# A change to a kernel

A Trainium2 kernel in raw Bass. Each change is traced through the code before it is run; then its result is given, and at the end why.

## The inputs

From the reference program:

~~~python
D_MODEL = 1024
BATCH = 1
SEQ = 512
DEPTH = 1
CHUNK = 64
D_RNN = 1024
RNN_BLOCKS = 16
RNN_BLOCK_DIM = D_RNN // RNN_BLOCKS
CONV_WIDTH = 4
LRU_C = 8.0
N_HEADS = 16
N_KV_HEADS = 4
HEAD_DIM = 64
D_ATTN = N_HEADS * HEAD_DIM
D_KV = N_KV_HEADS * HEAD_DIM
IDX_HEADS = 8
IDX_DIM = 64
TOPK_MAX = 256
D_FF = 4 * D_MODEL
N_BRANCHES = 2
EPS = 1e-6
SPLITS = (D_RNN, D_RNN, D_ATTN, D_KV, D_KV, IDX_HEADS * IDX_DIM, IDX_DIM, IDX_HEADS, N_BRANCHES * D_MODEL)
D_IN = D_RNN + D_RNN + D_ATTN + D_KV + D_KV + IDX_HEADS * IDX_DIM + IDX_DIM + IDX_HEADS + N_BRANCHES * D_MODEL
MEM_LEN = 256
GLA_HEADS = 4
GLA_DK = 64
GLA_DV = 128
GLA_RANK = 16
GLA_TAU = 16.0
GLA_CHUNK = 64
SWA_HEADS = 8
SWA_KV_HEADS = 2
SWA_DH = 64
WINDOW = 128
REL_BUCKETS = 32
REL_MAX_DIST = 128
CROSS_HEADS = 4
CROSS_DH = D_MODEL // CROSS_HEADS
D_FF_2 = 2816
CONV_WIDTH_2 = 3
GLA_KW = GLA_HEADS * GLA_DK
GLA_VW = GLA_HEADS * GLA_DV
SWA_QW = SWA_HEADS * SWA_DH
SWA_KVW = SWA_KV_HEADS * SWA_DH
def setup_inputs(seed=0):
    out = dict(first_inputs(seed))
    for name, value in second_inputs(seed + 1).items():
        if name != "x":
            out[name + "_2"] = value
    return out
def setup_inputs(seed=0):
    import zlib
    import numpy as np
    out = dict(_drawn_inputs(seed))
    spreads = {}
    factors = {'norm1_w': 3.591,
     'rg_ba': 8.0,
     'rg_bx': 8.0,
     'q_norm_w': 8.0,
     'k_norm_w': 8.0,
     'idx_k_norm_w': 6.307,
     'gate_b': 8.0,
     'norm2_w': 2.814,
     'norm_mix_2': 4.761,
     'b_alpha_2': 3.636,
     'gla_gain_2': 8.0,
     'sinks_2': 45.048,
     'norm_cross_2': 8.0,
     'norm_mem_2': 8.0,
     'norm_ffn_2': 15.76,
     'conv_b_2': 32.405,
     'norm_final_2': 8.076}
    for name, (base, spread) in spreads.items():
        noise = np.random.default_rng([zlib.crc32(name.encode()), seed]).standard_normal(out[name].shape)
        drawn = base * np.exp(spread * noise) if base else spread * noise
        out[name] = __import__('jax').numpy.asarray(drawn.astype(out[name].dtype))
    for name, factor in factors.items():
        out[name] = (out[name] * factor).astype(out[name].dtype)
    return out
~~~

## The kernel

This version passes the check below. Parts that the changes do not touch are left out, as marked.

~~~python
from contextlib import ExitStack
import numpy as np
import concourse.bass as bass
from concourse import mybir
F32 = mybir.dt.float32
F32R = mybir.dt.float32r
BF16 = mybir.dt.bfloat16
I32 = mybir.dt.int32
ALU = mybir.AluOpType
ACT = mybir.ActivationFunctionType
AX = mybir.AxisListType.X
ds = bass.ds
P = 128
T = 512
D = 1024
KT = D // P
QT = T // P
MEM = 256
EPS = 1e-6
SLOTS = 4
PIECES = 4
J_IK = 0
J_IQ = 1
J_K = 5
J_Q = 7
J_RNN = 15
J_V = 31
J_G0 = 33
J_MIX = 34
J_G1 = 49
J_OA = 57
J_OUT = 65
J_FF = 73
J_IN2 = 137
J_OUT2 = 156
J_QC = 164
J_MEM = 172
J_OC = 188
J_FF2 = 196
FF2_GROUPS = (8, 8, 6)
J_END = J_FF2 + 2 * sum(FF2_GROUPS) + 8 * len(FF2_GROUPS)
assert J_END % SLOTS == 0
VEC = {}
NVEC = 0
# ... lines 45 to 50 left out
UNSEEN = -2.0e38
TAKEN = -3.0e38
TOP_K = 128
Y_ATT = 9
ATT_FIRST = ((3, 0), (3, 1), (2, 0), (2, 1), (0, 0), (0, 1))
ATT_LAST = ((1, 0), (1, 1))
ATT_ORDER = ATT_FIRST + ATT_LAST
MASKED = -1.0e30
GELU_A = 0.7978845608028654
GELU_B = 0.044715
GELU_ROOT = (GELU_A * GELU_B) ** 0.5
class Steps:
    def __init__(self, eng, sem):
        self.eng, self.sem, self.n, self.more = eng, sem, 0, 0
    def did(self, ins):
        ins.then_inc(self.sem, 1)
        self.n += 1
    def wait(self):
        self.eng.wait_ge(self.sem, self.more + self.n)
    def enter(self, i, per):
        self.more = self.more + i * per
        return self.n
    def leave(self, began, count, per, more):
        assert self.n - began == per, (self.n - began, per)
        self.n, self.more = began + per * count, more
def heads_of_tile(t):
    return (t, 4 + t) if t < 4 else (4 + t, 8 + t)
def build(nc, w_all, x_t, mem_t, vecs, consts, rg_w, consts2, row_table, out):
    with ExitStack() as ctx:
        def sb(name, shape, dt=F32):
            return ctx.enter_context(nc.sbuf_tensor(name, shape, dt))
        def sem(name):
            return ctx.enter_context(nc.semaphore(name))
# ... lines 84 to 108 left out
        def tiles(i, n=1):
            return arena[:, i:i + n, :]
        def flat(ap):
            return ap.rearrange("p a b -> p (a b)")
# ... lines 113 to 129 left out
        PAD = 8
# ... lines 131 to 173 left out
        job_ps = [ctx.enter_context(nc.psum_tensor(f"job{i}", [P, T], F32)) for i in range(2)]
        s_ps = [ctx.enter_context(nc.psum_tensor(f"score{i}", [P, T], F32)) for i in range(3)]
        t_ps = [ctx.enter_context(nc.psum_tensor(f"turn{i}", [P, T], F32)) for i in range(2)]
        o_ps = ctx.enter_context(nc.psum_tensor("o", [P, T], F32))
        rnn_ps = ((s_ps[0], s_ps[1]), (s_ps[2], o_ps))
        def score_of(qt, h):
            ps, c = (((s_ps[0], 3 * P), (s_ps[1], 3 * P)), ((s_ps[2], 0), (t_ps[0], 0)),
                     ((s_ps[0], 0), (s_ps[1], 0)), ((t_ps[0], 0), (t_ps[1], 0)))[qt][h]
            return ps[:, c:c + P * (qt + 1)]
        turned = ((t_ps[0], t_ps[1]), (s_ps[0], s_ps[1]), (s_ps[2], t_ps[0]))
        def bank(k):
            return s_ps[k - 2] if 2 <= k < 5 else job_ps[k % 2]
# ... lines 186 to 189 left out
        SEMS = {}
        def s(name):
            if name not in SEMS:
                SEMS[name] = sem(name)
            return SEMS[name]
        def vcol(name, i=0, n=1):
            if isinstance(i, int):
                return vec[:, VEC[name] + i:VEC[name] + i + n]
            return vec[:, ds(i + VEC[name], n)]
        def at(t, i):
            return t[:, i, :] if isinstance(i, int) else flat(t[:, ds(i, 1), :])
# ... lines 201 to 217 left out
        def _(pool):
            with pool.Fori(0, J_END // SLOTS) as i:
                for sl in range(SLOTS):
                    pool.wait_ge(s("hi_ready"), i * SLOTS + (sl + 1))
                    for piece in range(PIECES):
                        c = slice(piece * KT * P // PIECES, (piece + 1) * KT * P // PIECES)
                        nc.gpsimd.tensor_tensor(w_lo[:, sl, c], raw[:, sl, c], w_hi[:, sl, c].bitcast(F32),
                                                ALU.subtract).then_inc(s("lo_ready"), 1)
# ... lines 226 to 228 left out
        top8 = small[:, 96:120]
        nmax, rsum, rinv = [small[:, c:c + 8].rearrange("p (h t) -> p h t", t=4) for c in (96, 104, 112)]
        kqn = small[:, 132:133]
        g_dec = small[:, 0:16].rearrange("p (a n) -> p a n", n=8)
        g_end = small[:, 16:32].rearrange("p (a n) -> p a n", n=8)
        w_max = [small[:, 32 + 4 * i:36 + 4 * i] for i in range(2)]
        w_sum = [small[:, 40 + 4 * i:44 + 4 * i] for i in range(2)]
        w_snk = [small[:, 48 + 4 * i:52 + 4 * i] for i in range(2)]
        w_inv = [small[:, 56 + 4 * i:60 + 4 * i] for i in range(2)]
        neg_sinks = small[:, 64:72]
        @block.tensor
        def _(pe):
            mm, tp = nc.tensor.matmul, nc.tensor.transpose
            def block_of(k, kts, hi, lo, n=T, last=7, pieces=False):
                sl, ps = k % SLOTS, bank(k)
                for kt in kts:
                    if pieces and kt % (KT // PIECES) == 0:
                        pe.wait_ge(s("lo_ready"), k * PIECES + kt * PIECES // KT + 1)
                    c = slice(kt * P, kt * P + P)
                    mm(ps[:, 0:n], w_hi[:, sl, c], hi[:, kt, 0:n], start=kt == 0, stop=False)
                    mm(ps[:, 0:n], w_hi[:, sl, c], lo[:, kt, 0:n], start=False, stop=False)
                    ins = mm(ps[:, 0:n], w_lo[:, sl, c], hi[:, kt, 0:n], start=False, stop=kt == last)
                return ins
            def early(k, m):
                return isinstance(m, int) and k + 4 * m < J_RNN
            def open_job(k, m=0):
                if not early(k, m):
                    pe.wait_ge(s("lo_ready"), m * (4 * PIECES) + (k + 1) * PIECES)
                if not (isinstance(m, int) and k + 4 * m < 5):
                    pe.wait_ge(s("job_taken"), 4 * m + (k - 1) if k > 6 else 2)
            def job(k, hi, lo, m=0, n=T, last=7, tiles_ready=None):
                open_job(k, m)
                if tiles_ready is None:
                    block_of(k, range(last + 1), hi, lo, n, last, early(k, m)).then_inc(s("job_done"), 1)
                    return
                counts, base = tiles_ready
                for kt in range(last + 1):
                    pe.wait_ge(counts, base + kt + 1)
                    ins = block_of(k, [kt], hi, lo, n, last, early(k, m))
                ins.then_inc(s("job_done"), 1)
            def sum_stat(src, col, rhs, tokens=QT):
                for t in range(tokens):
                    ins = mm(sums[:, t, col:col + 2], src[:, t * P:t * P + P], rhs, start=True, stop=True)
                return ins
            def norm_sum(n):
                pe.wait_ge(s("acc_done"), 8 * n + 8)
                sum_stat(acc, 20, ones2).then_inc(s("norm_sum"), 1)
            def spread(ps, col, tokens=QT, rows=slice(0, P)):
                for t in range(tokens):
                    ins = mm(ps[rows, t * P:t * P + P],
                             rcol[:, t, col:col + 1].to_broadcast([P, rows.stop - rows.start]),
                             ident, start=True, stop=True)
                return ins
            def norm_job(n, k, hi, lo, width=T, tokens=QT):
                open_job(k)
                block_of(k, range(0, 5), hi, lo, width, 7, early(k, 0))
                pe.wait_ge(s("norm_inv"), n)
                spread(t_ps[0], 0, tokens).then_inc(s("norm_spread"), 1)
                block_of(k, range(5, 8), hi, lo, width, 7, early(k, 0)).then_inc(s("job_done"), 1)
            job(J_IK, a_hi, a_lo, tiles_ready=(s("xlo_ready"), 0))
            job(J_IQ, a_hi, a_lo)
            job(J_IQ + 1, a_hi, a_lo)
            pe.wait_ge(s("const_landed"), 16)
            norm_sum(0)
            norm_job(1, J_IQ + 2, a_hi, a_lo)
            pe.wait_ge(s("qk_sq"), 1)
            sum_stat(sq[:, 0], 22, halves).then_inc(s("ik_sum"), 1)
            for t in range(QT):
                ins = tp(t_ps[1][:, t * P:t * P + P], p1[:, 0, t * P:t * P + P], ident)
            ins.then_inc(s("iw_turned"), 1)
            job(J_IQ + 3, a_hi, a_lo)
            pe.wait_ge(s("qk_inv"), 1)
            pe.wait_ge(s("rstd_ready"), 1)
            spread(t_ps[0], 1).then_inc(s("qk_spread"), 1)
            job(J_K, a_hi, a_lo)
            job(J_K + 1, a_hi, a_lo)
            pe.wait_ge(s("ik_landed"), 16)
            pe.wait_ge(s("job_taken"), 5)
            for n in range(24):
                t, h = 1 + n // 8, n % 8
                if n >= 3:
                    pe.wait_ge(s("idx_relu"), n - 2)
                mm(s_ps[n % 3][:, 0:P * (t + 1)], p1[:, J_IQ + h // 2, t * P:t * P + P],
                   ikz[:, h % 2, 0:P * (t + 1)], start=True, stop=True).then_inc(s("idx_mm"), 1)
            job(J_Q, a_hi, a_lo)
            for c in range(2):
                pe.wait_ge(s("qk_sq"), c + 2)
                sum_stat(sq[:, 1 - c], 16 + 2 * c, halves).then_inc(s("qk_sum"), 1)
            pe.wait_ge(s("ik_normed"), 1)
            pe.wait_ge(s("iw_ready"), 1)
            for k in range(8):
                job(J_Q + k + 1, a_hi, a_lo)
                if k == 0:
                    pe.wait_ge(s("qk_inv"), 2)
                    for c in range(2):
                        spread(t_ps[c], 4 + 2 * c, rows=slice(0, 64))
                        spread(t_ps[c], 5 + 2 * c, rows=slice(64, 128)).then_inc(s("qk_spread"), 1)
                pe.wait_ge(s("qk_sq"), k + 4)
                for t in range(QT):
                    ins = mm(sums[:, t, 2 * k:2 * k + 2], sq[:, (k + 1) % 2, t * P:t * P + P], halves,
                             start=True, stop=True)
                ins.then_inc(s("qk_sum"), 1)
            job(J_RNN + 1, a_hi, a_lo)
            pe.wait_ge(s("qk_root"), 3)
            def rnn_gates(f):
                u = f % 2
                pe.wait_ge(s("conv_done"), f + 1)
                for c in range(2):
                    ins = mm(rnn_ps[u][c][:], rgw[:, f, c * P:c * P + P], rc[u], start=True, stop=True)
                ins.then_inc(s("rnn_mm"), 1)
            def scores(p, which):
                for qt, h in which:
                    r = slice(64 * h, 64 * h + 64)
                    mm(score_of(qt, h), q_raw[r, p, qt * P:qt * P + P], kn[r, p // 4, 0:P * (qt + 1)],
                       start=True, stop=True).then_inc(s("att_mm"), 1)
            def turn_values():
                for c in range(2):
                    pe.wait_ge(s("job_taken"), J_V + c + 1)
                    if c == 1:
                        pe.wait_ge(s("att_max"), 2)
                    for t in range(QT):
                        ins = tp((o_ps, t_ps[1])[c][:, t * P:t * P + P], v_raw[:, c, t * P:t * P + P], ident)
                    ins.then_inc(s("v_turned"), 1)
            def turn(p, e):
                qt = (3, 2, 1)[e]
                for h in range(2):
                    ps = turned[e][h]
                    if e < 2:
                        pe.wait_ge(s("att_prob"), 8 * p + 2 * e + h + 1)
                    else:
                        pe.wait_ge(s("att_prob"), 8 * p + 7 + h)
                        if h == 1:
                            pe.wait_ge(s("turn_act"), 4 * p + 1)
                        tp(ps[:, 0:P], prob[h][:, 0, 0:P], ident)
                    c = P if e == 2 else 0
                    for kt in range(qt + 1):
                        ins = tp(ps[:, c + kt * P:c + kt * P + P], prob[h][:, qt, kt * P:kt * P + P], ident)
                    ins.then_inc(s("att_turn"), 1)
            def pair(p):
                k = J_MIX + 2 * p
                if p > 0:
                    scores(p, ATT_FIRST)
                open_job(k)
                block_of(k, range(0, 2), a_hi, a_lo)
                pe.wait_ge(s("att_max"), 8 * p + 2)
                if p == 0:
                    pe.wait_ge(s("rnn_tanh"), 8)
                scores(p, ATT_LAST)
                block_of(k, range(2, 8), a_hi, a_lo).then_inc(s("job_done"), 1)
                if p == 0:
                    turn_values()
                    pe.wait_ge(s("rlo_ready"), 8)
                open_job(k + 1)
                block_of(k + 1, range(0, 1), b_hi, b_lo)
                if p == 0:
                    pe.wait_ge(s("vz_ready"), 2)
                turn(p, 0)
                block_of(k + 1, range(1, 3), b_hi, b_lo)
                turn(p, 1)
                block_of(k + 1, range(3, 5), b_hi, b_lo)
                turn(p, 2)
                block_of(k + 1, range(5, 8), b_hi, b_lo).then_inc(s("job_done"), 1)
                pe.wait_ge(s("turn_act"), 4 * p + 4)
                pe.wait_ge(s("turn_dve"), 2 * p + 2)
                if p >= 1:
                    pe.wait_ge(s("att_out"), p)
                for kt in range(4):
                    for h in range(2):
                        r = slice(64 * h, 64 * h + 64)
                        ins = mm(o_ps[r, kt * P:T], v_kept[p // 4][:, kt, r], prob_t[h][:, kt, kt * P:T],
                                 start=kt == 0, stop=kt == 3, skip_group_check=True)
                ins.then_inc(s("att_pv"), 1)
            pe.wait_ge(s("rgw_landed"), 16)
            for i in range(4):
                k = J_RNN + 4 * i
                job(k + 2, a_hi, a_lo)
                job(k + 3, a_hi, a_lo)
                rnn_gates(2 * i)
                job(k + 4, a_hi, a_lo)
                rnn_gates(2 * i + 1)
                if i == 3:
                    pe.wait_ge(s("k_normed"), 2)
                    pe.wait_ge(s("rnn_tanh"), 7)
                    scores(0, ATT_FIRST)
                job(k + 5, a_hi, a_lo)
            job(J_G0, a_hi, a_lo)
            for p in range(8):
                pair(p)
            def jobs8(k, hi, lo, m=0, tiles_ready=None, n=T, last=7):
                with pe.Fori(0, 2) as i:
                    for c in range(4):
                        job(k + c, hi, lo, m=i + m, n=n, last=last, tiles_ready=tiles_ready if c == 0 else None)
            for c in range(1, 8):
                job(J_G1 + c, a_hi, a_lo)
            jobs8(J_OA, b_hi, b_lo, tiles_ready=(s("ylo_ready"), 0))
            jobs8(J_OUT, a_hi, a_lo, tiles_ready=(s("mlo_ready"), 0))
            job(J_FF, b_hi, b_lo, tiles_ready=(s("xlo_ready"), 8))
            norm_sum(1)
            norm_job(2, J_FF + 1, b_hi, b_lo)
            for c in range(2, 8):
                job(J_FF + c, b_hi, b_lo)
            jobs8(J_FF + 8, a_hi, a_lo, tiles_ready=(s("flo_ready"), 0))
            with pe.Fori(1, 4) as g:
                with pe.Fori(0, 2) as i:
                    for c in range(4):
                        job(J_FF + c, b_hi, b_lo, m=g * 4 + i)
                with pe.Fori(0, 2) as i:
                    for c in range(4):
                        job(J_FF + 8 + c, a_hi, a_lo, m=g * 4 + i,
                            tiles_ready=(s("flo_ready"), g * 8) if c == 0 else None)
            def in2_jobs(first, n):
                for k in range(J_IN2 + first, J_IN2 + first + n):
                    job(k, b_hi, b_lo)
            job(J_IN2, b_hi, b_lo, tiles_ready=(s("xlo_ready"), 16))
            norm_sum(2)
            norm_job(3, J_IN2 + 1, b_hi, b_lo)
            in2_jobs(2, 1)
            pe.wait_ge(s("c2_landed"), 16)
            pe.wait_ge(s("job_taken"), J_IN2 + 1)
            mm(s_ps[2][:, 0:384], rel_rows, bucket, start=True, stop=True).then_inc(s("rel_mm"), 1)
            for c in range(2):
                ins = mm(s_ps[c][:], w_alpha[:, c * P:c * P + P], in2[:, 12, :], start=True, stop=True)
            ins.then_inc(s("gla_z"), 1)
            in2_jobs(3, 7)
            pe.wait_ge(s("job_taken"), J_IN2 + 9)
            for h in range(4):
                if h == 2:
                    in2_jobs(10, 1)
                if h >= 2:
                    pe.wait_ge(s("gvt_ready"), h - 1)
                for t in range(QT):
                    ins = tp(t_ps[h % 2][:, t * P:t * P + P], in2[:, 4 + h, t * P:t * P + P], ident)
                ins.then_inc(s("gv_turned"), 1)
            in2_jobs(11, 1)
            pe.wait_ge(s("gvt_ready"), 4)
            pe.wait_ge(s("gk_end"), 2)
            for c in range(2):
                for t in range(QT):
                    ins = tp(t_ps[c][:, t * P:t * P + P], in2[:, 2 + c, t * P:t * P + P], ident)
                ins.then_inc(s("gk_turned"), 1)
            def gla_products(c2):
                for t in range(QT):
                    c = slice(t * P, t * P + P)
                    for h in (2 * c2, 2 * c2 + 1):
                        r = slice(64 * (h % 2), 64 * (h % 2) + 64)
                        ins = mm((s_ps + s_ps)[h][:, c], g_ki[r, c2, c], g_qd[r, c2, c], start=True, stop=True)
                ins.then_inc(s("gla_att"), 1)
            gla_products(0)
            in2_jobs(12, 1)
            pe.wait_ge(s("at_ready"), 1)
            gla_products(1)
            pe.wait_ge(s("get_ready"), 2)
            for m in range(4):
                if m >= 1:
                    in2_jobs(12 + m, 1)
                    pe.wait_ge(s("state_taken"), 2 * m)
                for h in range(4):
                    out_r = slice(64 * (h % 2), 64 * (h % 2) + 64)
                    for n in (2 * m, 2 * m + 1)[0:1 if m == 3 else 2]:
                        r = slice(64 * (n % 2), 64 * (n % 2) + 64)
                        ins = mm(t_ps[n % 2][out_r, h * P:h * P + P], g_ke[r, m, h * 64:h * 64 + 64],
                                 g_vt[h][r, m, :], start=True, stop=True)
                ins.then_inc(s("state_mm"), 1)
            in2_jobs(16, 1)
            pe.wait_ge(s("state_taken"), 7)
            def go_square_sum(h):
                pe.wait_ge(s("go_sq"), h + 1)
                if h >= 2:
                    pe.wait_ge(s("go_root"), h - 1)
                for t in range(QT):
                    ins = mm(go_sums[h][:, t, 0:2], sq[:, h % 2, t * P:t * P + P], ones2, start=True, stop=True)
                ins.then_inc(s("go_sum"), 1)
            def go_spread(h):
                pe.wait_ge(s("go_inv"), h + 1)
                if h >= 2:
                    pe.wait_ge(s("go_normed"), h - 1)
                spread(job_ps[h % 2], 4 + h).then_inc(s("go_spread"), 1)
            for c2 in range(2):
                pe.wait_ge(s("at_ready"), 2 * c2 + 2)
                if c2 == 1:
                    in2_jobs(17, 1)
                    go_square_sum(0)
                    go_square_sum(1)
                    pe.wait_ge(s("go_ready"), 2)
                    pe.wait_ge(s("go_sq"), 2)
                for half in range(2):
                    h = 2 * c2 + half
                    for t in range(QT):
                        c = slice(t * P, t * P + P)
                        mm((o_ps, s_ps[1])[half][:, c], g_vt[h][:, t, :], g_at[h][:, c], start=t == 0, stop=False,
                           skip_group_check=True)
                for n in range(1, 8):
                    for half in range(2):
                        r = slice(64 * half, 64 * half + 64)
                        c = slice(64 * n, 64 * n + 64)
                        ins = mm((o_ps, s_ps[1])[half][:, c], g_st[r, c2, n, :], g_qd[r, c2, c],
                                 start=False, stop=n == 7, skip_group_check=True)
                        if n == 7:
                            ins.then_inc(s("go_mm"), 1)
            in2_jobs(18, 1)
            go_square_sum(2)
            go_square_sum(3)
            pe.wait_ge(s("job_taken"), J_OUT2)
            go_spread(0)
            go_spread(1)
            for t in range(QT):
                ins = tp(t_ps[0][:, t * P:t * P + P], in2[:, 18, t * P:t * P + P], ident)
            ins.then_inc(s("sv_turned"), 1)
            def bias_band(c):
                mm(t_ps[(c + 1) % 2][:], flip, s_toep[:, 2 * c:2 * c + 2, :], start=True, stop=True).then_inc(
                    s("bias_mm"), 1)
            pe.wait_ge(s("toep_landed"), 16)
            pe.wait_ge(s("go_root"), 4)
            bias_band(0)
            pe.wait_ge(s("swa_values"), 1)
            bias_band(1)
            for c in (2, 3):
                pe.wait_ge(s("bias_ready"), c - 1)
                bias_band(c)
            banks = ((s_ps[0], s_ps[1]), (s_ps[2], o_ps))
            def swa_scores(n):
                t, half = n // 2, n % 2
                if n >= 2:
                    pe.wait_ge(s("swa_max"), 4 * (n - 1))
                for b in range(QT):
                    k0 = max(b - 1, 0) * P
                    c0 = b % 2 * 256 + (P if b == 0 else 0)
                    ins = mm(banks[n % 2][b // 2][:, c0:b % 2 * 256 + 256], in2[:, 13 + t, b * P:b * P + P],
                             s_kz[:, half, k0:(b + 1) * P], start=True, stop=True)
                ins.then_inc(s("swa_mm"), 1)
            pe.wait_ge(s("swa_keys"), 1)
            swa_scores(0)
            swa_scores(1)
            swa_scores(2)
            go_spread(2)
            go_spread(3)
            for n in range(8):
# ... lines 566 to 602 left out
            def cross_scores(c):
# ... lines 604 to 611 left out
                ins.then_inc(s("cr_mm"), 1)
            def turn_values(c):
                pe.wait_ge(s("job_taken"), J_MEM + 8 + 2 * c + 2)
                pe.wait_ge(s("cr_pt"), 2 * min(c + 2, 4))
                for kk in range(2):
                    for e in range(2):
                        ins = tp(t_ps[0][:, (e * 2 + kk) * P:(e * 2 + kk + 1) * P],
                                 c_vt[:, 2 * c + kk, e * P:e * P + P], ident)
                ins.then_inc(s("cv_turned"), 1)
# ... lines 621 to 655 left out
            job(J_MEM + 11, a_hi, a_lo, n=MEM)
            turn_values(0)
            cross_scores(3)
            job(J_MEM + 12, a_hi, a_lo, n=MEM)
            turn_probabilities(2)
            job(J_MEM + 13, a_hi, a_lo, n=MEM)
            turn_values(1)
            job(J_MEM + 14, a_hi, a_lo, n=MEM)
            turn_probabilities(3)
            job(J_MEM + 15, a_hi, a_lo, n=MEM)
            turn_values(2)
            cross_values(0)
            pe.wait_ge(s("cv_ready"), 3)
            turn_values(3)
            for c in (1, 2, 3):
                cross_values(c)
# ... lines 672 to 711 left out
        def _(act):
            fn = nc.scalar.activation
            def split(k, m=0):
                sl = k % SLOTS
                act.wait_ge(raw_landed[sl], 16 * m + 16 * (k // SLOTS + 1))
                if not (isinstance(m, int) and k + 4 * m < SLOTS):
                    act.wait_ge(s("job_done"), 4 * m + (k - 3))
                fn(w_hi[:, sl], raw[:, sl], ACT.Copy).then_inc(s("hi_ready"), 1)
            def norm_root(n, tokens=QT):
                act.wait_ge(s("norm_sum"), n)
                fn(rcol[:, 0:tokens, 0], sums[:, 0:tokens, 20], ACT.Sqrt, scale=1.0 / D, bias=eps).then_inc(
                    s("norm_root"), 1)
            def take_rstd(n, dst=None, w=T):
                act.wait_ge(s("norm_spread"), n)
                fn(rstd[:] if dst is None else dst, t_ps[0][:, 0:w], ACT.Copy).then_inc(s("rstd_ready"), 1)
            def square_tile(n, f, src):
                if 8 * n + f >= 2:
                    act.wait_ge(s("acc_done"), max(8 * n + f - 1, 1))
                fn(sq[:, f % 2, :], src, ACT.Square).then_inc(s("sq_ready"), 1)
            def prep(n, f, name, hi):
                square_tile(n, f, x[:, f, :])
                fn(hi[:, f, :], x[:, f, :], ACT.Copy, scale=vcol(name, f)).then_inc(s("xhi_ready"), 1)
            def load_x():
                for c in range(4):
                    act.dma_start(x[:, 2 * c:2 * c + 2, :],
                                  x_t[2 * c:2 * c + 2].rearrange("k p t -> p k t")).then_inc(x_landed[c], 16)
            act.dma_start(vec[:], vecs).then_inc(s("vec_landed"), 16)
            load_x()
            act.dma_start(cst[:], consts).then_inc(s("const_landed"), 16)
            act.wait_ge(s("vec_landed"), 16)
            fn(small[:, 0:8], vcol("lam", 0, 8), ACT.Abs).then_inc(s("lam_step"), 1)
            act.wait_ge(s("lam_step"), 1)
            fn(small[:, 0:8], small[:, 0:8], ACT.Exp, scale=-1.0).then_inc(s("lam_step"), 1)
            act.wait_ge(s("lam_step"), 2)
            fn(small[:, 0:8], small[:, 0:8], ACT.Ln, bias=1.0).then_inc(s("lam_step"), 1)
            for f in range(8):
                act.wait_ge(x_landed[f // 2], 16)
                fn(a_hi[:, f, :], x[:, f, :], ACT.Copy, scale=vcol("norm1", f)).then_inc(s("xhi_ready"), 1)
                if f == 0:
                    split(0)
            for f in range(8):
                if f in (0, 3, 6):
                    split(1 + f // 3)
                square_tile(0, f, x[:, f, :])
            split(4)
            act.wait_ge(s("const_landed"), 16)
            norm_root(1)
            take_rstd(1)
            split(5)
            act.wait_ge(s("job_taken"), 1)
            act.wait_ge(s("acc_done"), 8)
            fn(sq[:, 0, :], p1[:, 0, :], ACT.Square).then_inc(s("qk_sq"), 1)
            split(6)
            act.wait_ge(s("ik_sum"), 1)
            fn(rcol[:, :, 1], sums[:, :, 22], ACT.Sqrt, scale=1.0 / 64, bias=eps).then_inc(s("qk_root"), 1)
            act.wait_ge(s("iw_turned"), 1)
            fn(iw, t_ps[1][:].rearrange("p (t c) -> p t c", c=P)[:, :, 64:72], ACT.Copy,
               scale=float((64 ** -0.5) * (8 ** -0.5))).then_inc(s("iw_ready"), 1)
            split(7)
            act.wait_ge(s("ik_normed"), 1)
            act.dma_start(ikz[64:128, 1, :], ikz[0:64, 0, :]).then_inc(s("ik_landed"), 16)
            act.dma_start(rgw, rg_w.rearrange("f p c -> p f c")).then_inc(s("rgw_landed"), 16)
            split(8)
            split(9)
            for n in range(24):
                t = 1 + n // 8
                act.wait_ge(s("idx_mm"), n + 1)
                if n >= 2:
                    act.wait_ge(s("idx_acc"), n - 1)
                fn(rel[:, n % 2, 0:P * (t + 1)], s_ps[n % 3][:, 0:P * (t + 1)], ACT.Relu).then_inc(s("idx_relu"), 1)
                if n == 12:
                    act.wait_ge(s("job_taken"), J_K + 1)
                    fn(sq[:, 1, :], p1[:, J_K, :], ACT.Square).then_inc(s("qk_sq"), 1)
            act.wait_ge(s("job_taken"), J_K + 2)
            fn(sq[:, 0, :], p1[:, J_K + 1, :], ACT.Square).then_inc(s("qk_sq"), 1)
            act.wait_ge(s("qk_sum"), 2)
            fn(rcol[:, :, 4:8], sums[:, :, 16:20], ACT.Sqrt, scale=1.0 / 64, bias=eps).then_inc(s("qk_root"), 1)
            with act.Fori(0, 2) as i:
                for c in range(4):
                    split(J_Q + 3 + c, i)
                    act.wait_ge(s("job_taken"), i * 4 + (J_Q + c + 1))
                    act.wait_ge(s("qk_sum"), i * 4 + (c + 1))
                    fn(sq[:, (c + 1) % 2, :], at(q_raw, i * 4 + c), ACT.Square).then_inc(s("qk_sq"), 1)
            act.wait_ge(s("qk_sum"), 10)
            fn(rq[:], sums[:, :, 0:16], ACT.Sqrt, bias=eps64).then_inc(s("qk_root"), 1)
            split(J_RNN + 3)
            split(J_RNN + 4)
            def scol(c0, f):
                return small[:, c0 + f:c0 + f + 1] if isinstance(f, int) else small[:, ds(f + c0, 1)]
            def conv_head(f):
                u = f % 2
                act.wait_ge(s("job_taken"), J_RNN + 2 * f + 1)
                if f >= 2:
                    act.wait_ge(s("rnn_m"), f - 1)
                fn(rc[u], rx[u][:, PAD:PAD + T], ACT.Identity, scale=vcol("conv_w", f + 24),
                   bias=vcol("conv_b", f)).then_inc(s("conv_head"), 1)
            def gelu_square(f):
                act.wait_ge(s("job_taken"), J_RNN + 2 * f + 2)
                fn(sq[:, f % 2, :], rg[f % 2], ACT.Square, scale=GELU_ROOT).then_inc(s("gelu_sq"), 1)
            def gelu_tanh(f):
                act.wait_ge(s("gelu_p"), f + 1)
                fn(sq[:, f % 2, :], sq[:, f % 2, :], ACT.Tanh).then_inc(s("gelu_tanh"), 1)
            def rnn_decay(f):
                u = f % 2
                act.wait_ge(s("rnn_mm"), f + 1)
                if f >= 2:
                    act.wait_ge(s("rlo_ready"), f - 1)
                fn(rr[u], rnn_ps[u][0][:], ACT.Tanh, scale=0.5, bias=scol(32, f)).then_inc(s("act_step"), 1)
                fn(ri[u], rnn_ps[u][1][:], ACT.Tanh, scale=0.5, bias=scol(40, f)).then_inc(s("rnn_tanh"), 1)
                act.wait_ge(s("rnn_tanh"), f + 1)
                fn(ra[u], rr[u], ACT.Exp, scale=scol(16, f), bias=scol(16, f)).then_inc(s("act_step"), 1)
                fn(rt[u], rr[u], ACT.Exp, scale=scol(8, f), bias=scol(8, f)).then_inc(s("act_step"), 1)
                fn(rr[u], rr[u], ACT.Tanh, scale=scol(24, f), bias=scol(24, f)).then_inc(s("rnn_a"), 1)
            def rnn_root(f):
                act.wait_ge(s("rnn_m"), f + 1)
                fn(rt[f % 2], rt[f % 2], ACT.Sqrt, scale=0.25).then_inc(s("rnn_root"), 1)
            def rnn_high(f):
                act.wait_ge(s("rnn_y"), f + 1)
                fn(b_hi[:, f, :], rt[f % 2], ACT.Copy).then_inc(s("rhi_ready"), 1)
            conv_head(0)
            for i in range(4):
                k, f = J_RNN + 4 * i, 2 * i
                gelu_square(f)
                split(k + 5)
                conv_head(f + 1)
                split(k + 6)
                gelu_square(f + 1)
                rnn_decay(f)
                gelu_tanh(f)
                split(k + 7)
                rnn_decay(f + 1)
                gelu_tanh(f + 1)
                split(k + 8)
                if i < 3:
                    conv_head(f + 2)
                rnn_root(f)
                rnn_root(f + 1)
                rnn_high(f)
                rnn_high(f + 1)
            def values():
                for c in range(2):
                    act.wait_ge(s("v_turned"), c + 1)
                    fn(v_kept[c], (o_ps, t_ps[1])[c][:].rearrange("p (t c) -> p t c", c=P), ACT.Copy).then_inc(
                        s("vz_ready"), 1)
            def exponentials(p, which):
                for qt, h in which:
                    w = P * (qt + 1)
                    act.wait_ge(s("att_max"), 8 * p + ATT_ORDER.index((qt, h)) + 1)
                    fn(prob[h][:, qt, 0:w], prob[h][:, qt, 0:w], ACT.Exp, bias=nmax[:, h, qt:qt + 1], scale=-1.0,
                       accum_out=rsum[:, h, qt:qt + 1]).then_inc(s("att_exp"), 1)
            def take_turned(p):
                for e, qt in enumerate((3, 2)):
                    for h in range(2):
                        act.wait_ge(s("att_turn"), 6 * p + 2 * e + h + 1)
                        if e == 0 and h == 0 and p >= 1:
                            act.wait_ge(s("att_pv"), p)
                        fn(prob_t[h][:, 0:qt + 1, qt * P:qt * P + P],
                           turned[e][h][:, 0:P * (qt + 1)].rearrange("p (k c) -> p k c", c=P),
                           ACT.Copy).then_inc(s("turn_act"), 1)
            act.wait_ge(s("params_ready"), 1)
            for p in range(8):
                if p == 0:
                    exponentials(p, ATT_FIRST)
                    split(J_MIX + 2)
                split(J_MIX + 2 * p + 3)
                if p > 0:
                    exponentials(p, ATT_FIRST)
                split(J_MIX + 2 * p + 4)
                exponentials(p, ATT_LAST)
                if p == 0:
                    values()
                act.wait_ge(s("job_taken"), J_MIX + 2 * p + 1)
                fn(gate, gate, ACT.Tanh, scale=0.5, bias=scol(48, p)).then_inc(s("gate_ready"), 1)
                take_turned(p)
                act.wait_ge(s("att_pv"), p + 1)
                fn(y_att[:, p, :], o_ps[:], ACT.Copy).then_inc(s("att_out"), 1)
            act.wait_ge(s("att_pv"), 8)
            act.wait_ge(s("att_out"), 8)
            load_x()
            for f in range(8):
                if f >= 1:
                    split(J_G1 + 3 + f)
                fn(b_hi[:, f, :], y_att[:, f, :], ACT.Copy).then_inc(s("yhi_ready"), 1)
                act.wait_ge(s("job_taken"), J_G1 + f + 1)
                fn(sg1[:, f, :], sq[:, 0, :] if f == 0 else sg1[:, f, :], ACT.Tanh, scale=0.5,
                   bias=scol(56, f)).then_inc(s("sg_ready"), 1)
            with act.Fori(0, 2) as i:
                for c in range(4):
                    split(J_OA + 3 + c, i)
                    act.wait_ge(s("mix_ready"), i * 4 + (c + 1))
                    fn(at(a_hi, i * 4 + c), at(mix, i * 4 + c), ACT.Copy, scale=0.5).then_inc(s("mhi_ready"), 1)
            for f in range(8):
                split(J_OUT + 3 + f)
                act.wait_ge(s("job_taken"), J_OUT + f + 1)
                prep(1, f, "norm2", b_hi)
            def ff_hidden(c, g, i):
                n = g * 8 + i * 4 + (c + 1)
                act.wait_ge(s("job_taken"), g * 16 + i * 4 + (J_FF + c + 1))
                fn(act_s[:, c % 2, :], act_t[:, c % 2, :], ACT.Square).then_inc(s("ff_sq"), 1)
                fn(at(a_hi, i * 4 + c), act_t[:, c % 2, :], ACT.Square).then_inc(s("fhi_ready"), 1)
            split(J_FF + 3)
            norm_root(2)
            split(J_FF + 4)
            take_rstd(2)
            for c in range(8):
                if c >= 2:
                    split(J_FF + 3 + c)
                ff_hidden(c % 4, 0, c // 4)
            with act.Fori(0, 2) as i:
                for c in range(4):
                    split(J_FF + 11 + c, i)
            with act.Fori(1, 3) as g:
                with act.Fori(0, 2) as i:
                    for c in range(4):
                        split(J_FF + 3 + c, g * 4 + i)
                        ff_hidden(c, g, i)
                with act.Fori(0, 2) as i:
                    for c in range(4):
                        split(J_FF + 11 + c, g * 4 + i)
            with act.Fori(0, 2) as i:
                for c in range(4):
                    split(J_FF + 3 + c, i + 12)
                    ff_hidden(c, 3, i)
            act.dma_start(c2[:, 0:768], consts2).then_inc(s("c2_landed"), 16)
            for f in range(8):
                split(J_FF + 59 + f)
                act.wait_ge(s("job_taken"), J_FF + 57 + f)
                prep(2, f, "mix", b_hi)
            split(J_IN2 + 3)
            norm_root(3)
            split(J_IN2 + 4)
            take_rstd(3)
            split(J_IN2 + 5)
            split(J_IN2 + 6)
            act.wait_ge(s("rel_mm"), 1)
            fn(row_sb[:, 0:384], s_ps[2][:, 0:384], ACT.Copy).then_inc(s("rel_row"), 1)
            act.wait_ge(s("rel_row"), 1)
            act.dma_start(row_table, row_sb[0:8, 0:384]).then_inc(s("row_stored"), 16)
            split(J_IN2 + 7)
            for c in range(2):
                act.wait_ge(s("z_min"), c + 1)
                fn(sq[:, c, :], s_ps[c][:], ACT.Abs, bias=vcol("b_alpha", c)).then_inc(s("gla_ln"), 1)
            act.wait_ge(s("gla_ln"), 2)
            for c in range(2):
                fn(sq[:, c, :], sq[:, c, :], ACT.Exp, scale=-1.0).then_inc(s("gla_ln"), 1)
            act.wait_ge(s("gla_ln"), 4)
            for c in range(2):
                fn(sq[:, c, :], sq[:, c, :], ACT.Ln, bias=1.0).then_inc(s("gla_ln"), 1)
            split(J_IN2 + 8)
            act.wait_ge(s("row_stored"), 16)
            for c in range(2):
                act.wait_ge(s("bc_ready"), 2)
                if c == 1:
                    act.wait_ge(s("gk_end"), 1)
                else:
                    act.wait_ge(s("g_end_ready"), 1)
                    fn(g_dec, g_end, ACT.Exp, scale=1 / 16).then_inc(s("gla_dec"), 1)
                fn(g_e, g_bc[:, c, :], ACT.Exp, scale=1 / 16).then_inc(s("gla_exp"), 1)
                fn(sq[:, 0, :], g_bc[:, c, :], ACT.Exp, scale=-1 / 16).then_inc(s("gla_exp"), 1)
                act.wait_ge(s("gla_left"), c + 1)
                fn(sq[:, 1, :], sq[:, 1, :], ACT.Exp, scale=1 / 16).then_inc(s("gla_exp"), 1)
                split(J_IN2 + 9 + 2 * c)
                split(J_IN2 + 10 + 2 * c)
            split(J_IN2 + 13)
            act.wait_ge(s("gk_end"), 2)
            for h in range(4):
                if h == 2:
                    split(J_IN2 + 14)
                act.wait_ge(s("gv_turned"), h + 1)
                fn(g_vt[h], t_ps[h % 2][:].rearrange("p (t c) -> p t c", c=P), ACT.Copy).then_inc(
                    s("gvt_ready"), 1)
            split(J_IN2 + 15)
            for c in range(2):
                act.wait_ge(s("gk_turned"), c + 1)
                fn(g_ke[:, :, c * P:c * P + P], t_ps[c][:].rearrange("p (t c) -> p t c", c=P),
                   ACT.Copy).then_inc(s("get_ready"), 1)
            for k in range(16, 20):
                split(J_IN2 + k)
                if k == 17:
                    act.wait_ge(s("job_taken"), J_IN2 + 13)
                    for h in range(4):
                        fn(in2[:, 8 + h, :], in2[:, 8 + h, :], ACT.Silu).then_inc(s("gr_silu"), 1)
            def go_take(h):
                act.wait_ge(s("go_mm"), h + 1)
                fn(g_o[:, h, :], (o_ps, s_ps[1])[h % 2][:], ACT.Copy).then_inc(s("go_ready"), 1)
                if h >= 2:
                    act.wait_ge(s("go_sum"), h - 1)
                fn(sq[:, h % 2, :], (o_ps, s_ps[1])[h % 2][:], ACT.Square).then_inc(s("go_sq"), 1)
            def go_square_root(h):
                act.wait_ge(s("go_sum"), h + 1)
                fn(rcol[:, :, 4 + h], go_sums[h][:, :, 0], ACT.Sqrt, scale=1.0 / P, bias=eps).then_inc(s("go_root"), 1)
            go_take(0)
            go_take(1)
            go_square_root(0)
            split(J_IN2 + 20)
            go_square_root(1)
            go_take(2)
            go_take(3)
            split(J_IN2 + 21)
            act.dma_start(s_toep, bass.AP(row_table.tensor, 0, [[1, P], [384, 8], [1, 256]])).then_inc(
                s("toep_landed"), 16)
            go_square_root(2)
            go_square_root(3)
            def bias_copy(c):
                act.wait_ge(s("bias_mm"), c + 1)
                fn(s_bias[:, 2 * c:2 * c + 2, :], t_ps[(c + 1) % 2][:].rearrange("p (h c) -> p h c", c=256),
                   ACT.Copy, scale=8.0).then_inc(s("bias_ready"), 1)
            bias_copy(0)
            act.wait_ge(s("sv_turned"), 1)
            act.wait_ge(s("swa_zero"), 1)
            v4 = t_ps[0][:].rearrange("p (t c) -> p t c", c=P)
            fn(s_vz[:, 0, :, 0:64], v4[:, :, 0:64], ACT.Copy)
            fn(s_vz[:, 1, :, 64:128], v4[:, :, 64:128], ACT.Copy).then_inc(s("swa_values"), 1)
            for c in range(1, 4):
                bias_copy(c)
            def swa_exp(n):
                t, half = n // 2, n % 2
                head = t + 4 * half
                for b in range(QT):
                    c = slice(P if b == 0 else 0, 256)
                    act.wait_ge(s("swa_max"), 4 * n + b + 1)
                    fn(s_p[half][:, b, c], s_p[half][:, b, c], ACT.Exp, bias=w_max[half][:, b:b + 1], scale=-1.0,
                       accum_out=w_sum[half][:, b:b + 1]).then_inc(s("swa_exp"), 1)
                fn(w_snk[half], w_max[half], ACT.Exp, bias=vcol("sinks", head)).then_inc(s("swa_exp"), 1)
# ... lines 1036 to 1081 left out
            def cross_exp(c):
                act.wait_ge(s("cr_max"), c + 1)
                for q in range(QT):
                    fn(c_p[c % 2][:, q, :], bank2[c % 2][q // 2][:, q % 2 * 256:q % 2 * 256 + 256], ACT.Exp,
                       bias=w_max[c % 2][:, q:q + 1], scale=1 / 16,
                       accum_out=w_sum[c % 2][:, q:q + 1]).then_inc(s("cr_exp"), 1)
            def cross_probabilities(c):
                act.wait_ge(s("cr_inv"), c + 1)
                for q in range(QT):
                    ins = fn(c_p[c % 2][:, q, :], c_p[c % 2][:, q, :], ACT.Copy, scale=w_inv[c % 2][:, q:q + 1])
                ins.then_inc(s("cr_prob"), 1)
            def take_turned(c):
                for e in range(2):
                    act.wait_ge(s("cr_turn"), 2 * c + e + 1)
                    fn(c_pt[c][e], t_ps[e][:], ACT.Copy).then_inc(s("cr_pt"), 1)
            def take_values(c):
                act.wait_ge(s("cv_turned"), c + 1)
                fn(c_v[:, :, 2 * c * P:(2 * c + 2) * P], t_ps[0][:].rearrange("p (e c) -> p e c", c=2 * P),
                   ACT.Copy).then_inc(s("cv_ready"), 1)
            def high_values(c):
                for k in range(2):
                    act.wait_ge(s("cr_pv"), 2 * c + k + 1)
                    fn(a_hi[:, 2 * c + k, :], job_ps[k][:], ACT.Copy).then_inc(s("chi_ready"), 1)
# ... lines 1105 to 1183 left out
        def _(dve):
# ... lines 1185 to 1187 left out
            def stt(out_, a, sc, b, op0=ALU.mult, op1=ALU.mult):
                return v.scalar_tensor_tensor(out=out_, in0=a, scalar=sc, in1=b, op0=op0, op1=op1)
            def tt(out_, a, b, op):
                return v.tensor_tensor(out_, a, b, op)
            def ts(out_, a, s1, s2=None, op0=ALU.mult, op1=ALU.bypass):
                if s2 is None:
                    return v.tensor_scalar(out_, a, s1, None, op0)
                return v.tensor_scalar(out_, a, s1, s2, op0, op1)
            def done(k, m=0):
                dve.wait_ge(s("job_done"), 4 * m + (k + 1))
            def take(k, dst, m=0, w=T, by=None):
                done(k, m)
                tt(dst, bank(k)[:, 0:w], rstd[:] if by is None else by, ALU.mult).then_inc(s("job_taken"), 1)
            def norm_inverse(n, tokens=QT):
                dve.wait_ge(s("norm_root"), n)
                v.reciprocal(rcol[:, 0:tokens, 0], rcol[:, 0:tokens, 0]).then_inc(s("norm_inv"), 1)
                dve.wait_ge(s("rstd_ready"), n)
            def add_square(n, f):
                dve.wait_ge(s("sq_ready"), 8 * n + f + 1)
                if f == 0:
                    v.tensor_copy(acc[:], sq[:, 0, :]).then_inc(s("acc_done"), 1)
                else:
                    dve.wait_ge(s("acc_done"), 8 * n + f)
                    tt(acc[:], acc[:], sq[:, f % 2, :], ALU.add).then_inc(s("acc_done"), 1)
            def prep(n, f, name, hi, lo):
                add_square(n, f)
                lo_part(n, f, name, hi, lo)
            def lo_part(n, f, name, hi, lo):
                dve.wait_ge(s("xhi_ready"), 8 * n + f + 1)
                stt(lo[:, f, :], x[:, f, :], vcol(name, f), hi[:, f, :].bitcast(F32), ALU.mult,
                    ALU.subtract).then_inc(s("xlo_ready"), 1)
# ... lines 1219 to 1294 left out
            def gelu_inner(f):
                u = f % 2
                dve.wait_ge(s("gelu_sq"), f + 1)
                stt(sq[:, u, :], sq[:, u, :], GELU_A, rg[u], ALU.add, ALU.mult).then_inc(s("gelu_p"), 1)
            def rnn_input(f):
                u = f % 2
                dve.wait_ge(s("rnn_a"), f + 1)
                dve.wait_ge(s("conv_done"), f + 1)
                did(stt(ri[u], ri[u], 1.0, rc[u], ALU.add, ALU.mult))
                stt(rt[u], rt[u], 1.0, rr[u], ALU.add, ALU.mult).then_inc(s("rnn_m"), 1)
                dve.wait_ge(s("gelu_tanh"), f + 1)
                did(stt(sq[:, u, :], sq[:, u, :], 1.0, rg[u], ALU.add, ALU.mult))
# ... lines 1307 to 1315 left out
            def rnn_low(f):
                dve.wait_ge(s("rhi_ready"), f + 1)
                dve.wait_ge(s("rnn_y"), f + 1)
                tt(b_lo[:, f, :], rt[f % 2], b_hi[:, f, :].bitcast(F32), ALU.subtract).then_inc(s("rlo_ready"), 1)
            def att_scores(p, which):
                for qt, h in which:
                    w = P * (qt + 1)
                    e = ATT_ORDER.index((qt, h))
                    dve.wait_ge(s("att_mm"), 8 * p + (e + 3 if qt == 2 else e + 1))
                    v.tensor_tensor_reduce(prob[h][:, qt, 0:w], score_of(qt, h), keep[:, qt, 0:w],
                                           rq[:, qt, 2 * p + h:2 * p + h + 1], 3.0e38, ALU.add, ALU.min,
                                           nmax[:, h, qt:qt + 1]).then_inc(s("att_max"), 1)
            def att_probabilities(p, which):
                for qt, h in which:
                    w = P * (qt + 1)
                    dve.wait_ge(s("att_exp"), 8 * p + ATT_ORDER.index((qt, h)) + 1)
                    did(v.reciprocal(rinv[:, h, qt:qt + 1], rsum[:, h, qt:qt + 1]))
                    settle()
                    ts(prob[h][:, qt, 0:w], prob[h][:, qt, 0:w], rinv[:, h, qt:qt + 1]).then_inc(s("att_prob"), 1)
# ... lines 1335 to 1343 left out
            def att_mix(p):
                k = J_MIX + 2 * p + 1
                done(k)
                dve.wait_ge(s("gate_ready"), p + 1)
                stt(mix[:, p, :], gate, 1.0, job_ps[k % 2][:], ALU.add, ALU.mult).then_inc(s("job_taken"), 1)
# ... lines 1349 to 1430 left out
            def add_to_x(k, f):
                done(k)
                tt(x[:, f, :], x[:, f, :], job_ps[k % 2][:], ALU.add).then_inc(s("job_taken"), 1)
                dve.wait_ge(s("job_taken"), k + 1)
# ... lines 1435 to 1449 left out
            def ff_down(c, g, i):
                done(J_FF + 8 + c, g * 4 + i)
                xf = at(x, i * 4 + c)
                tt(xf, xf, job_ps[(J_FF + c) % 2][:], ALU.add).then_inc(s("job_taken"), 1)
# ... lines 1454 to 1473 left out
            def take_in2(first, n=1):
                for k in range(first, first + n):
                    take(J_IN2 + k, in2[:, in2_tile[k], :])
# ... lines 1477 to 1559 left out
            def go_norm(h):
                dve.wait_ge(s("go_spread"), h + 1)
                did(stt(g_o[:, h, :], g_o[:, h, :], vcol("gla"), job_ps[h % 2][:]))
                dve.wait_ge(s("gr_silu"), h + 1)
                settle()
                tt(g_o[:, h, :], g_o[:, h, :], in2[:, 8 + h, :], ALU.mult).then_inc(s("go_normed"), 1)
# ... lines 1566 to 1592 left out
            def y2_low(f):
                dve.wait_ge(s("y2hi"), f + 1)
                tt(a_lo[:, f, :], g_o[:, f, :] if f < 4 else job_ps[f % 2][:], a_hi[:, f, :].bitcast(F32),
                   ALU.subtract).then_inc(s("y2lo_ready"), 1)
# ... lines 1597 to 1630 left out
            def cross_max(c):
                dve.wait_ge(s("cr_mm"), c + 1)
                for b in range(2):
                    did(v.tensor_reduce(w_max[c % 2][:, 2 * b:2 * b + 2],
                                        banks[c % 2][b][:].rearrange("p (q c) -> p q c", c=MEM), AX, ALU.max))
                settle()
                ts(w_max[c % 2], w_max[c % 2], -1.0 / 16).then_inc(s("cr_max"), 1)
            def cross_inverse(c):
                dve.wait_ge(s("cr_exp"), 4 * c + 4)
                v.reciprocal(w_inv[c % 2], w_sum[c % 2]).then_inc(s("cr_inv"), 1)
            def take_keys(first, n):
                for f in range(first, first + n):
                    take(J_MEM + f, c_k[:, f, :], w=MEM, by=rstd_m)
            def take_values(first, n):
                for f in range(first, first + n):
                    take(J_MEM + 8 + f, c_vt[:, f, :], w=MEM, by=rstd_m)
            def low_values(c):
                for k in range(2):
                    dve.wait_ge(s("chi_ready"), 2 * c + k + 1)
                    tt(a_lo[:, 2 * c + k, :], job_ps[k][:], a_hi[:, 2 * c + k, :].bitcast(F32),
                       ALU.subtract).then_inc(s("clo_ready"), 1)
# ... lines 1652 to 1721 left out
def pack(w, cols=None):
    k, c = w.shape
    if c % P:
        w = np.concatenate([w, np.zeros((k, P - c % P), w.dtype)], axis=1)
    return w.reshape(k // P, P, -1, P).transpose(2, 1, 0, 3).reshape(-1, P, k)
def columns(a):
    return a.reshape(-1, P).T
def interleave(a, b):
    return np.stack([a, b], axis=1).reshape((-1,) + a.shape[1:])
# ... lines 1731 to 1804 left out
def kernel(**inputs):
# ... lines 1806 to 1809 left out
    args = {k: nc.dram_tensor(k, v.shape, F32, kind="ExternalInput").ap() for k, v in arrays.items()}
    row_table = nc.dram_tensor("row_table", (8, 384), F32, kind="Internal").ap()
    out = nc.dram_tensor("out_t", (KT, P, T), F32, kind="ExternalOutput").ap()
# ... lines 1813 to 1817 left out
~~~

## The check

Each version is built for the chip and then run in the instruction-level simulator with its race detector on. The run must end, and the outputs must be finite and agree with the reference within bounds. A version can fail by a data race, a semaphore race, a deadlock, NaN or inf, wrong values, a read of memory that it has not written, or a refusal by the build. The simulator fills memory that was never written with NaN and refuses most reads of bytes that still belong to an earlier tile. The race detector takes semaphore waits and drains, with what follows from them, as order. Queue order serves between TensorE's matmuls and transposes, except in the row-tile case below; on another engine it does not order a compute instruction's write after an earlier compute instruction's read, whatever the distance. It also counts as data races, when nothing orders them, two engines on one PSUM bank and 32-partition quadrant, reads included; two matmuls from different row tiles of one tiling mode into one bank and quadrant; and two Pool instructions in which different Q7 cores both read or both write the same 16 partitions, the cores being counted from each operand's start partition. A wait on an engine's compute instruction covers its earlier compute instructions. Most reads of SBUF or PSUM bytes last written under another tensor's name are refused, padding included.

## Change 1, to the kernel above

~~~diff
--- before.py
+++ after.py
@@ -376,7 +376,6 @@
                 scores(p, ATT_LAST)
                 block_of(k, range(2, 8), a_hi, a_lo).then_inc(s("job_done"), 1)
                 if p == 0:
-                    turn_values()
                     pe.wait_ge(s("rlo_ready"), 8)
                 open_job(k + 1)
                 block_of(k + 1, range(0, 1), b_hi, b_lo)
@@ -412,6 +411,8 @@
                     scores(0, ATT_FIRST)
                 job(k + 5, a_hi, a_lo)
             job(J_G0, a_hi, a_lo)
+            pe.wait_ge(s("rnn_tanh"), 8)
+            turn_values()
             for p in range(8):
                 pair(p)
             def jobs8(k, hi, lo, m=0, tiles_ready=None, n=T, last=7):
@@ -872,14 +873,13 @@
             for p in range(8):
                 if p == 0:
                     exponentials(p, ATT_FIRST)
+                    values()
                     split(J_MIX + 2)
                 split(J_MIX + 2 * p + 3)
                 if p > 0:
                     exponentials(p, ATT_FIRST)
                 split(J_MIX + 2 * p + 4)
                 exponentials(p, ATT_LAST)
-                if p == 0:
-                    values()
                 act.wait_ge(s("job_taken"), J_MIX + 2 * p + 1)
                 fn(gate, gate, ACT.Tanh, scale=0.5, bias=scol(48, p)).then_inc(s("gate_ready"), 1)
                 take_turned(p)
~~~

### Trace

1. Hunks in diff order.
 - Hunk 1 drops `turn_values()` from `pair(0)`, between the `job_done` of job 34 and the wait `rlo_ready` 8. It touches `o_ps`, `t_ps[1]`, `v_raw` and `v_turned`.
 - Hunk 2 adds `pe.wait_ge(s("rnn_tanh"), 8)` and `turn_values()` after `job(J_G0, ...)`, before `pair(0)`.
 - Hunk 3 moves the scalar engine's `values()` to directly after `exponentials(0, ATT_FIRST)`, ahead of `split(36)`. It reads `o_ps` and `t_ps[1]`, writes `v_kept[0..1]` and increments `vz_ready`.

2. Waits that go with the removed call. Inside `turn_values`, c = 0 waits `job_taken` ≥ 32 and c = 1 waits `job_taken` ≥ 33 and `att_max` ≥ 2; these travel with it. The old position also lay behind `rnn_tanh` 8 in `pair(0)`; the new line restates that wait. The old position followed `scores(0, ATT_LAST)` too, which is now later.

3. Is `o_ps` free at the new place? `rnn_ps[1]` is `(s_ps[2], o_ps)`, so f = 1, 3, 5, 7 put a gate there. The last reader is `fn(ri[u], rnn_ps[u][1][:], ACT.Tanh, ...)` for f = 7, whose increment is the eighth of `rnn_tanh`. The added wait therefore orders that read before the transposes.

4. Is `t_ps[1]` free? `score_of(3, 1)` is `t_ps[1]`. `ATT_ORDER` starts (3,0), (3,1), so `att_max` = 2 means the vector engine's reduction over that bank is finished. The earlier score matmul came from rows 64:128 and the transposes use all rows, but the `att_max` wait separates them through its reader. The remaining first scores use `s_ps[0]` and `s_ps[1]`, which the transposes do not touch.

5. What runs between the transposes and the scalar reads? `pair(0)` opens job 34 in `job_ps[0]`; `ATT_LAST` writes `s_ps[2]` and `t_ps[0]`; job 35 uses `job_ps[1]`. The first rewrite of `t_ps[1]` is `turn(0, 0)`, h = 1, after `pe.wait_ge(s("vz_ready"), 2)`, which is kept. `o_ps` is rewritten by the value matmuls, after the same wait and `turn_act` 4. No bank is overwritten early, nor are two engines on one bank: c = 0 is read from `o_ps` after `v_turned` 1 while c = 1 fills `t_ps[1]`.

6. Can the tensor engine stall forever? The new call needs `job_taken` 33, `att_max` 2 and `rnn_tanh` 8. `open_job(34)` already waits for `job_taken` k − 1 = 33, and the old `pair(0)` waited for `att_max` 2 and `rnn_tanh` 8 before job 34 signalled `job_done`. So all three were reachable with `job_done` at 34, which job 33 still provides. Its scores were issued at i = 3, before job 32.

7. Can the scalar engine stall? At `values()` it has issued splits through 35 (k + 8 = 27 + 8), all eight `rnn_tanh` increments and the first exponentials. `v_turned` 1 and 2 need job 33, whose split is among these, and the step 6 counts. Could `job_taken` 33 depend on `split(36)`? Job 36 lies behind `pair(0)`, which itself needs `job_taken` 33, so it cannot. `att_max` 6 was already awaited before `split(36)`. No cycle appears.

8. Later scalar work: `split(36)`, needing `job_done` 33, and the last exponentials, needing `att_max` 8, now follow `values()`. `scores(0, ATT_LAST)` does not wait for `vz_ready`, so it proceeds.

9. `v_raw` contents: tiles 0 and 1 are taken from jobs 31 and 32; counts 32 and 33 cover them on the in-order vector takes. `ident` has been in use since the index turn. `v_kept` is read by the value matmuls well after `vz_ready` 2.

10. Does the earlier write of `v_kept` meet a live older use of the same bytes? The old write followed `att_max` 8; the new one follows `att_max` 6. On the scalar engine, `rnn_high(7)` precedes it, having waited for `rnn_y` 8. If `v_kept` overlaid a recurrence buffer still read by `rnn_low(7)`, this would matter. The layout lines and the vector engine's main sequence are left out, so no overlap is established.

11. Semaphore sense: `v_turned` and `vz_ready` have one producer each with unchanged totals of 2, and all waits are for cumulative counts. No wait gains a second way of being met.

12. Weighing: every printed bank and count closes. The riskiest new access is the transpose into `o_ps` so soon after the gates; `pe.wait_ge(s("rnn_tanh"), 8)` closes it. The remaining doubt is the unseen placement of `v_kept`. The forecast is a pass.

Verdict before the run: it passes the check (chance of passing: 79 in 100).

### Result

The version failed with a data race.

~~~text
PsumBankConflict: PSUM bank conflict (core 0): PE WRITE(turn0) and the earlier DVE READ(turn0) both use PSUM bank 5, partitions 0-31, and nothing orders them: the earlier instruction is DVE instruction #305 and engine PE is only synchronized with DVE instructions through #302.
Prior Instruction I-9377 : DVE TENSOR_TENSOR_REDUCE_ADD_MIN wait:S[att_mm]>=8 out=[dt.float32@arena_set+12800:[[19456, 128], [1, 256]], dt.float32@small_set+101:[[144, 128], [1, 1]]] in=[dt.float32@turn0_set:[[512, 128], [1, 256]], dt.bfloat16@arena_set+29184:[[38912, 128], [1, 256]], 300000000000000000000000000000000000000, dt.float32@rq_set+17:[[64, 128], [1, 1]]] isa_opcode=174 verify=True op_name=TENSOR_TENSOR_REDUCE_ADD_MIN rd1_en=True subdim=0 shape=CustomDveShape.TTSS imm2=0.0 row=1 perf_max=0 stateful=False 
Current Instruction I-1314 :  PE Matmult wait:S[att_prob]>=1 out=[dt.float32@turn0_set:[[512, 128], [1, 128]]] in=[dt.float32@cst_set:[[520, 128], [1, 128]], dt.float32@arena_set+16896:[[19456, 128], [1, 128]]] start_tensor_calc=True stop_tensor_calc=True is_transpose=True tile_size=(128, 128) tile_position=(0, 0) 
~~~

## Trying a fix

The message sets the PE transpose of turn(0, 0), h = 0, into `t_ps[0]` (`att_prob` >= 1) against DVE #305. That instruction waits `att_mm` >= 8 and writes `small` column 101 = 96 + 4 + 1, so it is the (1, 1) reduction of `score_of(1, 1)`, which is `t_ps[0]`, and it makes `att_max` 8. PE knows DVE only through #302. Before the change, `values()` followed `exponentials(0, ATT_LAST)`, whose last wait is `att_max` 8, so `vz_ready` 2 carried that count to PE. The third hunk moved `values()` behind `ATT_FIRST` only, and `vz_ready` 2 now carries `att_max` 6. PE has to learn of `att_max` 8 before `turn(0, 0)`. A direct wait beside the `vz_ready` wait supplies it, keeps the early turn and copies, and also covers `turned[2]` on `s_ps[2]`, last read for `att_max` 7.

~~~diff
--- before.py
+++ after.py
@@ -382,4 +382,5 @@
                 if p == 0:
                     pe.wait_ge(s("vz_ready"), 2)
+                    pe.wait_ge(s("att_max"), 8)
                 turn(p, 0)
                 block_of(k + 1, range(1, 3), b_hi, b_lo)
~~~

The wait orders the (1, 1) read of `t_ps[0]` before its first transpose. It cannot add a deadlock: `vz_ready` 2 required the same count at this very place before the change, and both `ATT_LAST` score matmuls are issued earlier. No count changes. The pairs after p = 0 keep their old waits. The remaining risk is another order that rested on the late `vz_ready`, or an overlay in left-out lines; the printed banks show none, so a pass is likely. Chance of passing: 91 in 100.

The patched version passed the check.

The run confirms that `att_max` 8 closes the conflict on `t_ps[0]` and that no deadlock or second fault appears; the patched version was not run on a chip. The patch cures the fault. It gives up no part of the change: the early transposes and copies stay, and `turn(0, 0)` waits for a count that it needed before. The wait could also stand inside `turn(0, 0)`, ahead of its h = 0 transposes.

## Why change 1 failed

The check counts two engines on one PSUM bank and quadrant as a race unless waits order them, reads included, so a PE write needs an order after the vector engine's earlier read. Before the change, that order came only indirectly, through the scalar engine's place in its own program when it raised `vz_ready`.

A chip would be exposed as well: nothing keeps the transpose from starting before or during the read. The Trainium skill's PSUM page says the hardware does not arbitrate between two engines on one bank and quadrant, raises `PSUM_COLLISION`, and lets colliding readers mostly get wrong data. Not run on a chip.

The trace in hindsight. Step 5 is wrong. It notes that `ATT_LAST` writes "`s_ps[2]` and `t_ps[0]`", then follows only `t_ps[1]` and `o_ps` and concludes "No bank is overwritten early". `turned = ((t_ps[0], t_ps[1]), ...)` sends the h = 0 transposes of `turn(0, 0)` into `t_ps[0]`.

The trace took the kept `vz_ready` 2 wait to mean what it meant before. Step 10 even records `att_max` 8 becoming 6, but applies it only to `v_kept`; the pass of the patched version bears out that this placement was not the trouble. Step 8 looks at whether the tensor engine proceeds, not at the order it lost. Step 12's "every printed bank and count closes" falls with step 5.

The printed `exponentials`, `score_of` and `turn` show the lost edge. `att_prob` 1 comes after `att_exp` 1, the exponential of tile (3,0), and does not by itself imply the (1,1) reduction.

To carry over. When an engine's block moves earlier past one of its own waits, take each wait elsewhere on that block's semaphore and list what it used to prove. Here `vz_ready` 2 lost `att_max` 8, on which the reuse of `t_ps[0]` depended.
